# A change to a kernel

A Trainium2 kernel in raw Bass. Each change is traced through the code before it is run; then its result is given, and at the end why.

## The inputs

From the reference program:

~~~python
D_MODEL = 1024
BATCH = 1
SEQ = 256
DEPTH = 2
CHUNK = 64
N_MEM = 256
EPS = 1e-6
MASK_VALUE = -1e30
D_MIX = D_MODEL
HG_HEADS = 4
HG_DIM = D_MIX // 4 // HG_HEADS
D_A = HG_HEADS * HG_DIM
D_B = D_MIX // 4
CONV_W = 3
CONV_GROUPS = 4
D_C = D_MIX - D_A - D_B
MLA_HEADS = 8
MLA_V = D_C // MLA_HEADS
MLA_NOPE = 64
MLA_ROPE = 32
Q_LORA = D_MODEL // 4
KV_LORA = D_MODEL // 8
ROPE_THETA = 10000.0
Q_BLOCK = 128
SPLIT_SIZES = (D_A, D_A, D_A, D_A, D_B, D_B, D_B, Q_LORA, KV_LORA, MLA_ROPE)
D_IN = 4 * D_A + 3 * D_B + Q_LORA + KV_LORA + MLA_ROPE
XA_HEADS = 4
XA_DIM = D_MODEL // XA_HEADS
N_GROUPS = 4
EXPERTS_PER_GROUP = 8
N_EXPERTS = N_GROUPS * EXPERTS_PER_GROUP
TOP_K = 2
D_EXPERT = D_MODEL // 4
kernel_name = 'hybrid_chunk_causal_block'
~~~

The reference program's inputs, by name, type and shape:

~~~text
x: float32 [1, 256, 1024]
mem: float32 [1, 256, 1024]
positions: int32 [1, 256]
norm_mix: float32 [2, 1024]
w_in: float32 [2, 1024, 2208]
hgrn_lower_bounds: float32 [2, 256]
hgrn_norm: float32 [2, 64]
conv_w: float32 [2, 3, 256]
conv_norm: float32 [2, 256]
mla_q_norm: float32 [2, 256]
mla_w_uq: float32 [2, 256, 768]
mla_kv_norm: float32 [2, 128]
mla_w_ukv: float32 [2, 128, 1024]
mla_out_norm: float32 [2, 512]
w_out: float32 [2, 1024, 1024]
norm_cross: float32 [2, 1024]
norm_mem: float32 [2, 1024]
xa_wq: float32 [2, 1024, 1024]
xa_wk: float32 [2, 1024, 1024]
xa_wv: float32 [2, 1024, 1024]
xa_wo: float32 [2, 1024, 1024]
norm_ffn: float32 [2, 1024]
router_group_w: float32 [2, 1024, 4]
router_group_b: float32 [2, 4]
router_expert_w: float32 [2, 4, 1024, 8]
router_expert_b: float32 [2, 4, 8]
expert_w_gate: float32 [2, 32, 1024, 256]
expert_w_up: float32 [2, 32, 1024, 256]
expert_w_down: float32 [2, 32, 256, 1024]
final_norm: float32 [1024]
~~~

## The kernel

This version passes the check below. Parts that the changes do not touch are left out, as marked.

~~~python
from contextlib import ExitStack
import numpy as np
import concourse.bass as bass
from concourse import mybir
F32 = mybir.dt.float32
I32 = mybir.dt.int32
U8 = mybir.dt.uint8
U32 = mybir.dt.uint32
ALU = mybir.AluOpType
ACT = mybir.ActivationFunctionType
AX = mybir.AxisListType
P = 128
L = 2
S = 256
D = 1024
T = S // P
# ... lines 17 to 19 left out
EPS = 1e-6
# ... lines 21 to 28 left out
NE = NG * EG
# ... lines 30 to 32 left out
QUAD = 4
RING = 6
UNIT = 4096
# ... lines 36 to 38 left out
UNIT_DMAS = 1
LOADED = 16 * UNIT_DMAS
# ... lines 41 to 51 left out
UNIT_NUMBER = {unit[0]: n for n, unit in enumerate(UNITS)}
KEYS_VALUES = [unit[0] for unit in UNITS[:8]]
FIRST_KEYS_VALUES = KEYS_VALUES[:7]
OTHERS = [unit[0] for unit in UNITS[8:]]
OTHERS.insert(OTHERS.index("out0"), "xv3")
# ... lines 57 to 60 left out
UNIT_AT = [0]
# ... lines 62 to 64 left out
UNITS_PER_QUAD = 6
STEP_UNITS = QUADS_PER_STEP * UNITS_PER_QUAD
DRAIN = 6
EARLY = 6
EARLY_QUAD = 1
EARLY_ORDER = ((2, 0, 1, 3, 4), (0, 1, 5, 3, 2, 4))
assert STEP_UNITS % RING == 0
MOE_STEPS = NE // QUAD // QUADS_PER_STEP
EXPERT_UNITS = NE // QUAD * UNITS_PER_QUAD
PARTED = [EXPERT_UNITS - 3, EXPERT_UNITS - 2, EXPERT_UNITS - 1]
# ... lines 75 to 86 left out
def place_units(lay):
    buffers, last_in_ring, last_in_early = {}, [-1] * RING, []
    first_early = (EARLY_QUAD + 1) * UNITS_PER_QUAD - len(EARLY_ORDER[lay])
    for at, unit in enumerate(units_in_use_order(lay)):
        k = unit[1]
        if unit[0] == lay and first_early <= k < (EARLY_QUAD + 1) * UNITS_PER_QUAD:
            buffer = EARLY_ORDER[lay][k - first_early]
        elif unit[0] == lay and last_in_early and last_in_early[0][0] <= last_in_ring[0]:
            buffer = last_in_early.pop(0)[1]
        else:
            buffers[unit] = None
            last_in_ring = last_in_ring[1:] + [at]
            continue
        buffers[unit] = buffer
# ... lines 101 to 109 left out
    return next(n for n, use in enumerate(EARLY_USES) if use[:2] == (lay, k))
# ... lines 111 to 117 left out
def units_of_quads(lay, quads):
    return [unit for unit in units_in_use_order(lay) if unit[0] == lay and unit[1] // UNITS_PER_QUAD in quads or unit[0] != lay
            and next(q for q in NEXT_IN_QUAD if NEXT_IN_QUAD[q] == unit[1]) in quads]
def expert_ring_units(lay, quads):
    return [unit for unit in units_of_quads(lay, quads) if PLACED[lay][unit] is None]
RING_ORDER, LATER_ROUNDS_AT = [(0, name) for name in FIRST_KEYS_VALUES + OTHERS], []
# ... lines 124 to 129 left out
RING_AT = {unit: n for n, unit in enumerate(RING_ORDER)}
HALVED_BEHIND = ("xout1", 0)
SPARED = 1
KEPT = 3 * UNIT // 4
def refills_spared(n):
    return RING <= n < len(RING_ORDER) and RING_ORDER[n - RING][1] == SPARED
def halved(n):
    before = RING_ORDER[n - RING][1] if RING <= n < len(RING_ORDER) else None
    return HALVED_BEHIND.index(before) if before in HALVED_BEHIND else None
# ... lines 139 to 154 left out
def shape_tables():
# ... lines 156 to 169 left out
    half = ROPE // 2
# ... lines 171 to 177 left out
    put("eps", EPS)
# ... lines 179 to 184 left out
    return t, m.reshape(P, LEVELS * P)
# ... lines 186 to 214 left out
def hybrid_trunk(nc, tables, level_masks, a, out):
    with ExitStack() as ctx:
        def sb(name, shape, dt=F32, stack=ctx):
            return stack.enter_context(nc.sbuf_tensor(name, shape, dt))
        def sem(name):
            return ctx.enter_context(nc.semaphore(name))
        ring = [sb(f"ring{n}", [P, UNIT]) for n in range(RING)]
        early = [None] * EARLY
        early[4] = sb("early4", [P, UNIT])
        early[5] = sb("early5", [P, UNIT])
        h = early[4][:, 0:T * D].rearrange("p (t d) -> p t d", t=T)
        qT = early[4][:, T * D:UNIT].rearrange("p (t c s) -> p t c s", t=T, c=KC)
        oT = qT
        next_ahead = early[5][:, KC * S:UNIT].rearrange("p (c n) -> p c n", c=KC)
        memN = early[5][:, 0:KC * S].rearrange("p (c s) -> p c s", c=KC)
        result = early[5][:, 0:T * D].rearrange("p (t d) -> p t d", t=T)
        tab = sb("tab", [P, TABLE_W])
        lvmask = sb("lvmask", [P, LEVELS, P], U8)
        states = sb("states", [P, 3, 2, P])
        ptab = sb("ptab", [P, L, PARAM_W])
        w_rout = sb("w_rout", [P, KC, NG + NE])
        b_rout = sb("b_rout", [P, NG + NE])
        ropeT = sb("ropeT", [P, 2, S])
        def pm(lay, name):
            x, w = PARAMS[name]
            return ptab[:, lay, x:x + w]
# ... lines 241 to 247 stand in the diff
        nt = sb("nt", [P, 2])
        minus_half = sb("minus_half", [P, 2])
        mem_rs = sb("mem_rs", [P, 2])
        rounds_f = sb("rounds_f", [P, 1])
        rounds_i = sb("rounds_i", [P, 1], I32)
        def tb(name):
            x, w = TABLES[name]
            return tab[:, x:x + w]
        with ExitStack() as st:
            for n in (2, 3, 1, 0):
                early[n] = sb(f"early{n}", [P, UNIT], F32, st)
# ... lines 259 to 262 left out
        EARLY_REST = 2 * UNIT
# ... lines 264 to 295 left out
        with ExitStack() as st:
# ... lines 297 to 300 left out
            sel = sb("sel", [P, T, QUAD, SLOTS], F32, st)
            comb = sb("comb", [P, T, QUAD, SLOTS], F32, st)
# ... lines 303 to 312 left out
        bank = [ctx.enter_context(nc.psum_tensor(f"bank{n}", [P, 512], F32)) for n in range(8)]
        def sums(t, n):
            return bank[4 + 2 * t + n]
        counts = {"params": 32, "act_step": 0, "dve_step": 0, "sumsq": 13, "meansq": 6, "rstd0": 6, "normed": 6, "sig_q": 1,
# ... lines 317 to 322 left out
        M = {n: sem(n) for n in counts}
        def in_layer(lay, name, n):
            return lay * counts[name] + n
# ... lines 326 to 328 left out
        EXPERTS = [{n: sem(f"{n}{lay}") for n in of_experts} for lay in range(L)]
        LATER_ROUNDS = [{n: sem(f"later_{n}{lay}") for n in [n for n in of_experts if n not in ("rounds", "m_scatter")] + ["places_moved"]} for lay in range(L)]
        h_moved = sem("h_moved")
        h_back = sem("h_back")
        next_gained = sem("next_gained")
        unit_in = [sem(f"unit_in{n}") for n in range(RING)]
        early_in = [sem(f"early_in{n}") for n in range(EARLY)]
        unit_free = sem("unit_free")
        early_free = sem("early_free")
        half_free = sem("half_free")
        half_in = [sem(f"half_in{n}") for n in range(len(HALVED_BEHIND))]
        ahead_in = sem("ahead_in")
# ... lines 341 to 347 stand in the diff
        masks_in = spare_in = sem("masks_then_spare_in")
        positions_in = refill_in = sem("positions_then_refill_in")
        mem_sumsq = sem("mem_sumsq")
        mem_meansq = sem("mem_meansq")
        mem_rstd = sem("mem_rstd")
        mem_gained = sem("mem_gained")
        mem_scaled = sem("mem_scaled")
        rows_turned = sem("rows_turned")
        x_ready = sem("x_ready")
        rope_step = sem("rope_step")
        angles = sem("angles")
# ... lines 359 to 373 left out
        def _(sp):
# ... lines 375 to 377 left out
            def expert_unit(lay, k, dst):
                return dst[:, :], expert_units[bass.ds(lay * EXPERT_UNITS + k, 1)].rearrange("u p x -> p (u x)")
            def load_early(lay, n):
                behind = len(EARLY_ORDER[lay]) - EARLY_ORDER[lay].index(n)
                dst, src = expert_unit(lay, (EARLY_QUAD + 1) * UNITS_PER_QUAD - behind, early[n])
                sp.dma_start(dst, src).then_inc(early_in[n], 16)
            def load_quarter_early(lay, n, quarter):
                behind = len(EARLY_ORDER[lay]) - EARLY_ORDER[lay].index(n)
                dst, src = expert_unit(lay, (EARLY_QUAD + 1) * UNITS_PER_QUAD - behind, early[n])
                x = slice(quarter * UNIT // 4, (quarter + 1) * UNIT // 4)
                sp.dma_start(dst[:, x], src[:, x]).then_inc(early_in[n], 16)
            def static_unit(base, n):
# ... lines 390 to 392 left out
                if before == "in_b" and of == 0:
                    k = UNIT_NUMBER[NEXT_AHEAD]
                    src = fixed_units[1:2, UNIT_AT[k]:UNIT_AT[k + 1]].rearrange("l (p x) -> p (l x)", p=P)
                    sp.dma_start(next_ahead.rearrange("p c n -> p (c n)"), src).then_inc(ahead_in, 16)
# ... lines 397 to 406 left out
                if before == 0:
# ... lines 408 to 412 left out
                    dst, src = expert_unit(of, SPARED, ring[RING_AT[of, SPARED] % RING])
                    sp.dma_start(yy[:, :], src[:, KEPT:UNIT]).then_inc(spare_in, 16)
                    dst, src = expert_unit(of, RING_ORDER[RING_AT[of, SPARED] + RING][1], ring[RING_AT[of, SPARED] % RING])
                    sp.dma_start(dst[:, KEPT:UNIT], src[:, KEPT:UNIT]).then_inc(refill_in, 16)
                if halved(n) is not None:
                    sp.wait_ge(half_free, len(HALVED_BEHIND) * of + halved(n) + 1)
                    dst, src = expert_unit(lay, name, ring[slot])
                    sp.dma_start(dst[:, 0:UNIT // 2], src[:, 0:UNIT // 2]).then_inc(half_in[halved(n)], 16)
                    sp.wait_ge(unit_free, base + (n + 1))
                    sp.dma_start(dst[:, UNIT // 2:UNIT], src[:, UNIT // 2:UNIT]).then_inc(unit_in[slot], 16)
# ... lines 423 to 431 left out
                if isinstance(name, int):
                    dst, src = expert_unit(lay, name, ring[slot])
                    if name == SPARED or before == SPARED:
                        dst, src = dst[:, 0:KEPT], src[:, 0:KEPT]
                else:
                    k = UNIT_NUMBER[name]
                    dst = ring[slot][:, 0:unit_width(k)]
                    src = fixed_units[lay:lay + 1, UNIT_AT[k]:UNIT_AT[k + 1]].rearrange("l (p x) -> p (l x)", p=P)
                sp.dma_start(dst, src).then_inc(unit_in[slot], 16)
            def load_again(lay, k):
                n = early_buffer(lay, k)
# ... lines 443 to 451 stand in the diff
                for unit in units_of_quads(lay, quads):
                    if PLACED[lay][unit] is None:
                        static_unit(base, RING_AT[unit])
                    elif unit[1] >= (EARLY_QUAD + 1) * UNITS_PER_QUAD:
                        load_again(lay, unit[1])
            def step_units(base, lay, j):
                for u in range(STEP_UNITS):
                    slot = (LATER_ROUNDS_AT[lay] + u) % RING
                    sp.wait_ge(unit_free, base + (LATER_ROUNDS_AT[lay] + u + 1))
                    dst, src = expert_unit(lay, j * STEP_UNITS + u, ring[slot])
                    sp.dma_start(dst, src).then_inc(unit_in[slot], 16)
            sp.wait_ge(unit_free, 1)
            first = fixed_units[0, UNIT_AT[0]:UNIT_AT[1]].rearrange("(p h x) -> p h x", p=P, h=2)
            for n in range(2):
                half = slice(n * KC // 2 * S, (n + 1) * KC // 2 * S)
                sp.dma_start(memN.rearrange("p c s -> p (c s)")[:, half], a["mem_turned"][:, half]).then_inc(memT_in[n], 16)
                sp.dma_start(ring[0][:, half], first[:, n]).then_inc(part_in[0] if n == 0 else unit_in[0], 16)
# ... lines 469 to 473 left out
            sp.dma_start(h[:, :, :], a["x"].rearrange("b (t p) d -> p (b t) d", p=P)).then_inc(x_in, 16)
# ... lines 475 to 501 left out
        def _(pe):
# ... lines 503 to 520 left out
            def wait_number(base, n):
                pe.wait_ge(unit_in[n % RING], base + LOADED * (n // RING + 1))
            def wait_unit(base, name, of=None):
                wait_number(base, RING_AT[lay if of is None else of, name])
            def transposes(prefix, src, t, halves=(0, 1)):
                pe.wait_ge(M["normed"], in_layer(lay, "normed", {"mix": 0, "cross": 2}[prefix] + t + 1))
                for n in halves:
                    o = begin(f"{prefix}_xt{2 * t + n}")
                    for c in range(4):
                        mm = pe.transpose(o[:, c * P:c * P + P], src[:, t, 4 * n + c], ident)
# ... lines 531 to 565 left out
            def fill_keys(of, name, base, mem):
                if of and name == NEXT_AHEAD:
                    pe.wait_ge(ahead_in, LOADED)
# ... lines 569 to 604 left out
            def unit_memory(base, n, buffer, loads):
                if buffer is None:
                    if halved(n) is not None:
                        pe.wait_ge(half_in[halved(n)], LOADED * (lay + 1))
                    if refills_spared(n):
                        pe.wait_ge(refill_in, LOADED * (lay + 2))
                    wait_number(base, n)
                    return ring[n % RING]
                pe.wait_ge(early_in[buffer], LOADED * loads)
# ... lines 614 to 630 left out
            def up_spared(w):
                spared = yy.rearrange("p (e f) -> p e f", e=QUAD)
                pe.wait_ge(spare_in, LOADED * (lay + 2))
                for half in range(2):
                    for e in range(QUAD):
                        mm = pe.matmul(bank[2][32 * e:32 * e + 32, half * FE:half * FE + FE], xT[:, 2 * SPARED + 1, 32 * e:32 * e + 32],
                                       spared[:, e] if half else w[:, e, 0, 1], start=False, stop=False, tile_position=(0, 32 * e))
                return mm
            def up(E, q, base, units, free_before, part=range(4), first=False, parted=False):
                for n in part:
                    number, buffer, loads = units[n]
                    if first and n == 0:
                        pe.wait_ge(M["half_kept"], in_layer(lay, "half_kept", 3))
                    elif n % 2 == 0 or first:
                        pe.wait_ge(E["xt_ready"], q * 2 + (n // 2 + 1))
                    w = unit_memory(base, number, buffer, loads).rearrange("p (c w e f) -> p e w c f", e=QUAD, w=2, c=2)
                    for c in range(2):
                        if parted and c == 1:
                            pe.wait_ge(part_in[0], LOADED * (lay + 2))
                        if first and n == SPARED and c == 1:
                            mm = up_spared(w)
                            continue
                        for e in range(QUAD):
                            mm = pe.matmul(bank[2][32 * e:32 * e + 32, :], xT[:, 2 * n + c, 32 * e:32 * e + 32],
                                           w[:, e, :, c], start=(n == 0 and c == 0), stop=(n == 3 and c == 1), tile_position=(0, 32 * e))
                        if first and n == 0 and c == 0:
                            mm.then_inc(half_free, 1)
                        if n == 0 and c == 0 and free_before is not None:
                            pe.wait_ge(E["m_down"], q * 2)
                            pe.sem_inc(free_before, 1)
                    if n == 3:
                        mm.then_inc(E["m_up"], 1)
                    else:
                        mm.then_inc(freed(buffer), 1)
            def turn(E, q, odd, free_up, behind_job=None):
                pe.wait_ge(E["hid_ready"], q + 1)
                if behind_job is not None:
                    free_unit(behind_job, 1)
                pe.sem_inc(free_up, 1)
                of_hid, of_comb = bank[2][:, 256 - 256 * odd:512 - 256 * odd], bank[2][:, 256 * odd:256 * odd + 256]
                for c in range(2):
                    pe.transpose(of_hid[:, c * P:c * P + P], hid[:, c * P:c * P + P], ident)
                pe.wait_ge(E["comb_written"], q + 1)
                for t in range(T):
# ... lines 675 to 681 stand in the diff
                    number, buffer, loads = units[n]
                    if next_gathered:
                        pe.wait_ge(E["xt_ready"], (q + 1) * 2 + (n + 1))
                    w = down_view(unit_memory(base, number, buffer, loads))
                    for c in range(2):
                        for e in range(QUAD):
                            mm = pe.matmul(bank[n][32 * e:32 * e + 32, :], turned[:, 2 + c, 32 * e:32 * e + 32], w[:, e, c],
                                           start=(c == 0), stop=(c == 1), tile_position=(0, 32 * e))
                        if n == 0 and c == 0 and behind_job is not None:
                            free_unit(behind_job, 1)
                        if n == 1 and c == 0:
# ... lines 693 to 697 left out
                mm = pe.matmul(sums(t, n)[:, :], turned[:, 4 * odd + t], yy[:, n * 512:n * 512 + 512],
                               start=False, stop=False, skip_group_check=True)
                if "m_scatter" in E:
                    mm.then_inc(E["m_scatter"], 1)
            def scatter(E, q, odd, t):
                for n in range(2):
                    add_rows(E, q, odd, t, n)
            def last_quarter(E, units, j):
                q = QUADS - 1
                number, buffer, loads = units[j // 2]
                w = down_view(unit_memory(None, number, buffer, loads))
# ... lines 709 to 714 stand in the diff
                    if j == 2 and c == 0:
                        pe.wait_ge(E["m_down"], q * 2 + 2)
                        pe.sem_inc(freed(units[0][1]), 1)
                mm.then_inc(E["m_down"], 1)
            def add_last_quarter(E, j, t):
                q = QUADS - 1
                pe.wait_ge(E["ya_ready"] if j < 2 else E["yv_ready"], q + j % 2 + 1)
                x = slice(j % 2 * S, j % 2 * S + S)
                pe.matmul(sums(t, j // 2)[:, x], turned[:, 4 * (q % 2) + t], yy[:, j * S:j * S + S],
                          start=False, stop=True, skip_group_check=True).then_inc(E["m_scatter"], 1)
            def add_last_quarters(E, j):
                for t in range(T):
                    add_last_quarter(E, j, t)
            def last_down_and_scatter(E, units):
                pe.wait_ge(E["turned"], QUADS)
                last_quarter(E, units, 0)
                if lay == L - 1:
                    keep_busy(3, 4)
                last_quarter(E, units, 1)
                add_last_quarters(E, 0)
                if lay < L - 1:
                    last_quarter(E, units, 2)
                    add_last_quarters(E, 1)
                    last_quarter(E, units, 3)
                    add_last_quarters(E, 2)
                    add_last_quarters(E, 3)
# ... lines 741 to 751 stand in the diff
            def spread_rstd(n, diagonals):
                pe.matmul(bank[7][:, n * S:(n + 1) * S], tb("ones"), diagonals, start=True, stop=True).then_inc(rows_turned, 1)
            lay = 0
            pe.wait_ge(setup_done, 1)
            for _ in range(WARM_UP):
                pe.matmul(bank[7][:, 0:P], states[:, 0, 0], states[:, 0, 1], start=True, stop=True)
            o = begin("xk0")
            w = slot_view("xk0")
            for c in range(KC):
                if c % 2 == 0:
                    pe.wait_ge(mem_gained, c // 2 + 1)
                if c == 0:
                    pe.wait_ge(part_in[0], LOADED)
# ... lines 765 to 787 left out
            for lay in range(L):
                E = EXPERTS[lay]
# ... lines 790 to 841 left out
                for c in range(KC):
                    rows = slice(2 * ROPE * (c % 2), 2 * ROPE * (c % 2) + 2 * ROPE)
# ... lines 844 to 919 left out
                for n in range(2):
                    o = begin(f"ms{n}")
# ... lines 922 to 924 left out
                for n in range(4):
                    o = begin(f"ms{2 + n}")
# ... lines 927 to 951 left out
                for n in range(2):
                    o = begin(f"mo{n}")
                    for t in range(T):
                        for k in range(4):
                            hx = 4 * n + k
                            dst = o[64 * (k % 2):64 * (k % 2) + 64, (k // 2) * S + t * P:(k // 2) * S + (t + 1) * P]
                            for kt in range(t + 1):
                                mm = pe.matmul(dst, mV[:, kt, hx * MV:(hx + 1) * MV], mpt1[:, kt, hx] if t else mpt0[:, hx],
# ... lines 960 to 1080 left out
                keep_busy(2, 3)
# ... lines 1082 to 1096 left out
                def later_rounds(S, r):
                    with pe.If(r > 1):
                        with pe.Fori(MOE_STEPS, r * MOE_STEPS) as step:
                            base_j = pe.snap(ring_base)
                            pe.reg_add(ring_base, ring_base, LOADED * STEP_UNITS // RING)
# ... lines 1102 to 1162 left out
                keep_busy(3, 6)
                up(E, q, base, ups, None, (2,))
                up(E, q, base, ups, None, (3,), parted=True)
                if lay == L - 1:
                    keep_busy(3, 3)
                turn(E, q, q % 2, freed(ups[3][1]))
                if lay == L - 1:
                    keep_busy(3, 3)
# ... lines 1171 to 1174 left out
        def _(act):
# ... lines 1176 to 1179 left out
            def settle():
                act.wait_ge(M["act_step"], steps[0])
# ... lines 1182 to 1185 left out
            def last_sum_squares(junk):
                act.wait_ge(dve_emptied, emptied(lay, "xout2"))
                act.activation(junk[:, 0:D // 2], h[:, 1, 0:D // 2], ACT.Square, scale=D ** -0.5,
                               accum_out=ss[:, 2:3]).then_inc(M["sumsq"], 1)
                for half in range(2):
# ... lines 1191 to 1194 left out
                    x = slice(D // 2 + half * S, D // 2 + (half + 1) * S)
                    act.activation(junk[:, x], h[:, 1, x], ACT.Square, scale=D ** -0.5,
                                   accum_out=ss[:, 4 - half:5 - half]).then_inc(M["sumsq"], 1)
            def sum_squares(src, junk, t, ready=None):
                for n in range(2):
                    if ready:
                        act.wait_ge(dve_emptied, emptied(lay, f"{ready}{2 * t + n}"))
                    half = slice(n * D // 2, (n + 1) * D // 2)
                    act.activation(junk[:, half], src[:, t, half], ACT.Square, scale=D ** -0.5,
                                   accum_out=ss[:, 2 * t + n:2 * t + n + 1]).then_inc(M["sumsq"], 1)
            def sum_squares_by_halves(junk):
                for n in range(2):
                    half = slice(n * D // 2, (n + 1) * D // 2)
                    for t in range(T):
                        act.activation(junk[:, t, half], h[:, t, half], ACT.Square, scale=D ** -0.5,
                                       accum_out=ss[:, 2 * t + n:2 * t + n + 1]).then_inc(M["sumsq"], 1)
            def first_rstd(k, t):
                act.wait_ge(M["meansq"], in_layer(lay, "meansq", k + t + 1))
                act.activation(nt[:, t:t + 1], ms[:, t:t + 1], ACT.Ln).then_inc(M["act_step"], tick())
                settle()
                act.activation(rs0[:, t:t + 1], nt[:, t:t + 1], ACT.Exp, scale=-0.5).then_inc(M["rstd0"], 1)
            def last_half_rstd():
                act.wait_ge(M["meansq"], in_layer(lay, "meansq", 6))
                act.wait_ge(M["sumsq"], in_layer(lay, "sumsq", 13))
                act.activation(nt[:, 1:2], ss[:, 3:4], ACT.Ln, bias=ms[:, 1:2]).then_inc(M["act_step"], tick())
                settle()
                act.activation(rs0[:, 1:2], nt[:, 1:2], ACT.Exp, scale=-0.5).then_inc(M["rstd0"], 1)
            def copy_out(name, dst, src=None, of=None):
                o = job(name, of)
                act.activation(dst, o[:, :] if src is None else src(o), ACT.Copy).then_inc(act_emptied, 1)
# ... lines 1225 to 1237 left out
            def group_rstd(name, dst, n, done):
                o = job(name)
                act.activation(dst, o[:, :], ACT.Ln, bias=tb("eps"), scale=1.0 / n).then_inc(act_emptied, 1)
                act.wait_ge(act_emptied, emptied(lay, name))
                act.activation(dst, dst, ACT.Exp, scale=-0.5).then_inc(done, 1)
# ... lines 1243 to 1253 left out
            for t in range(T):
                act.activation(vv[:, t], mrow[:, t], ACT.Square, accum_out=ss[:, t:t + 1]).then_inc(mem_sumsq, 1)
            act.wait_ge(mem_meansq, 1)
            act.activation(nt[:, :], ms[:, :], ACT.Ln).then_inc(mem_rstd, 1)
# ... lines 1258 to 1260 left out
            act.wait_ge(x_in, 16)
            for lay in range(L):
                E = EXPERTS[lay]
                row = slice(lay, lay + 1)
# ... lines 1265 to 1323 left out
                for n in range(2):
                    o = job(f"mk{n}")
                    for odd in range(2):
                        rows = slice(NOPE * odd, NOPE * odd + NOPE)
# ... lines 1328 to 1414 left out
                def sum_squares_of_sums(E, t, n, x, added, into):
                    act.wait_ge(E["m_scatter"], 4 * (QUADS - 1) + added)
                    act.activation(hn[:, t, 4 * n:4 * n + 4].rearrange("p c k -> p (c k)")[:, x], sums(t, n)[:, x], ACT.Square, scale=D ** -0.5,
                                   accum_out=ss[:, into:into + 1]).then_inc(M["sumsq"], 1)
# ... lines 1419 to 1428 left out
                for q in range(QUADS):
# ... lines 1430 to 1433 left out
                    if q + 1 == QUADS:
# ... lines 1435 to 1437 left out
                        both = slice(0, 2 * S)
                        for t in range(T):
                            sum_squares_of_sums(E, t, 0, both, T + t + 1, 2 * t)
                        if lay < L - 1:
                            for t in range(T):
                                sum_squares_of_sums(E, t, 1, both, 3 * T + t + 1, 2 * t + 1)
                    else:
                        first_outputs(E, q)
                    if q + 1 == DRAIN:
                        if lay == 0:
                            keep_memory(1, NEXT_IN_QUAD[q])
                        later_rounds(LATER_ROUNDS[lay])
# ... lines 1450 to 1461 stand in the diff
                act.activation(result[:, t, 0:D // 2], result[:, t, 0:D // 2], ACT.Copy, scale=rs[:, t:t + 1]).then_inc(first_scaled, 1)
        @block.vector
        def _(dve):
            steps = [0]
            def tick():
                steps[0] += 1
                return 1
            def settle():
                dve.wait_ge(M["dve_step"], steps[0])
            def st(i):
                i.then_inc(M["dve_step"], tick())
# ... lines 1473 to 1479 left out
            def mean_square(k, t):
                dve.wait_ge(M["sumsq"], in_layer(lay, "sumsq", 2 * (k + t + 1) if k else T + t + 1))
                dve.tensor_scalar(ms[:, t:t + 1], ss[:, 2 * t:2 * t + 1], ss[:, 2 * t + 1:2 * t + 2], EPS, ALU.add, ALU.add).then_inc(M["meansq"], 1)
                dve.wait_ge(M["meansq"], in_layer(lay, "meansq", k + t + 1))
                st(dve.tensor_scalar(minus_half[:, t:t + 1], ms[:, t:t + 1], -0.5, None, ALU.mult))
            def refine(k, t):
                col = slice(t, t + 1)
# ... lines 1487 to 1490 left out
                st(dve.scalar_tensor_tensor(rs[:, col], nt[:, col], 1.5, rs0[:, col], ALU.add, ALU.mult))
                settle()
            def norm_tile(dst, k, t):
                refine(k, t)
                dve.tensor_scalar(dst.rearrange("p (c k) -> p c k", c=KC), h[:, t].rearrange("p (k c) -> p c k", c=KC),
# ... lines 1496 to 1501 left out
            def add_bank(prefix, t, n):
                hx = h[:, t, 512 * n:512 * n + 512]
                gone(dve.tensor_tensor(hx, hx, job(f"{prefix}{2 * t + n}")[:, :], ALU.add))
# ... lines 1505 to 1529 left out
            dve.tensor_tensor(lb_tmp[:, 2], lb_tmp[:, 0], lb_tmp[:, 1], ALU.add).then_inc(setup_done, 1)
# ... lines 1531 to 1537 left out
            dve.tensor_tensor(lb_tmp[:, 2], lb_tmp[:, 0], lb_tmp[:, 1], ALU.add).then_inc(setup_done, 1)
# ... lines 1539 to 1541 left out
            dve.tensor_scalar(lb_tab[:, 1], lb_tab[:, 0], -1.0, 1.0, ALU.mult, ALU.add).then_inc(setup_done, 1)
            dve.wait_ge(setup_done, 12)
            dve.wait_ge(mem_sumsq, 2)
            dve.tensor_scalar(ms[:, :], ss[:, 0:T], 1.0 / D, EPS, ALU.mult, ALU.add).then_inc(mem_meansq, 1)
# ... lines 1546 to 1548 left out
            dve.tensor_tensor(nt[:, :], nt[:, :], ms[:, :], ALU.mult).then_inc(setup_done, 1)
            dve.wait_ge(setup_done, 14)
            dve.tensor_scalar(nt[:, :], nt[:, :], -0.5, 1.5, ALU.mult, ALU.add).then_inc(setup_done, 1)
# ... lines 1552 to 1568 left out
            dve.wait_ge(x_in, 16)
            for lay in range(L):
                E = EXPERTS[lay]
# ... lines 1572 to 1598 left out
                def inverse_of_one_more(x):
                    st(dve.tensor_scalar(x, x, 1.0, 3e38, ALU.add, ALU.min))
# ... lines 1601 to 1608 left out
                for ct in range(2):
                    st(dve.tensor_scalar(dl[:, ct], dl[:, ct], lb_tab[:, 1, lay, ct:ct + 1], lb_tab[:, 0, lay, ct:ct + 1], ALU.mult, ALU.add))
# ... lines 1611 to 1613 left out
                dve.tensor_scalar(flat(kh), flat(dl), -1.0, 1.0, ALU.mult, ALU.add).then_inc(M["fgate"], 1)
# ... lines 1615 to 1618 left out
                for ct in range(2):
                    st(dve.tensor_tensor_scan(bcum[:, ct], tb("restart"), dl[:, ct], 0.0, ALU.mult, ALU.add))
# ... lines 1621 to 1681 left out
                for k in (1, 2):
                    for ct in range(2):
                        st(dve.scalar_tensor_tensor(cy[:, ct, k:], cu[:, ct, 0:S - k], w_conv[:, 2 - k, ct:ct + 1], cy[:, ct, k:], ALU.mult, ALU.add))
# ... lines 1685 to 1689 left out
                for odd in range(2):
                    rows = slice(2 * ROPE * odd, 2 * ROPE * odd + 2 * ROPE)
# ... lines 1692 to 1706 left out
                for odd in range(2):
                    for pair in range(2):
                        lo = slice(64 * odd, 64 * odd + 64)
                        st(dve.tensor_copy(states[lo, 0, pair, lo], diag(o0, pair, odd)))
                for ch, (o, off) in ((1, (o1, 0)), (2, (o0, 2))):
                    settle()
                    for odd in range(2):
                        for pair in range(2):
                            lo = slice(64 * odd, 64 * odd + 64)
                            st(dve.scalar_tensor_tensor(states[lo, ch, pair, lo], states[lo, ch - 1, pair, lo],
                                                        small[lo, 48 + 4 * pair + ch:49 + 4 * pair + ch], diag(o, pair + off, odd), ALU.mult, ALU.add))
# ... lines 1718 to 1721 left out
                for odd in range(2):
                    rows = slice(NOPE * (1 - odd), NOPE * (1 - odd) + NOPE)
# ... lines 1724 to 1741 left out
                gone(dve.tensor_tensor(dv, dv, o[:, :].rearrange("p (c s) -> p c s", c=2)[:, :, CHUNK:S], ALU.add))
# ... lines 1743 to 1754 left out
                for t, mp in enumerate((mp0, mp1)):
                    keys = P * (t + 1)
                    per = 4 if t == 0 else 2
                    for n in range(2 if t == 0 else 4):
                        o = job(f"ms{n if t == 0 else 2 + n}")[:, :].rearrange("p (k s) -> p k s", k=per)
                        dst = mp[:, n * per:(n + 1) * per]
                        st(dve.tensor_scalar(dst[:, :, 0:keys - 64], o[:, :, 0:keys - 64], QK ** -0.5, None, ALU.mult))
                        dve.wait_ge(M["dve_step"], steps[0])
                        gone(dve.tensor_scalar(dst[:, :, keys - 64:keys], o[:, :, keys - 64:keys], QK ** -0.5, tb("chunkmask"), ALU.mult, ALU.add))
                    dve.wait_ge(dve_emptied, emptied(lay, f"ms{1 if t == 0 else 5}"))
# ... lines 1765 to 1826 left out
                def logits(t):
                    o = job(f"router{t}")
                    gone(dve.scalar_tensor_tensor(lg[:, t, PADS:], o[:, 0:NG + NE], rs[:, t:t + 1], b_rout[:, :], ALU.mult, ALU.add))
# ... lines 1830 to 1835 left out
                def choose(t):
# ... lines 1837 to 1839 left out
                    st(dve.tensor_tensor(own[:, t].rearrange("p (g e) -> p g e", g=NG), of_experts[:, t].rearrange("p (g e) -> p g e", g=NG),
                                         penalty[:, t].unsqueeze(2).broadcast_to([P, NG, EG]), ALU.add))
# ... lines 1842 to 1846 left out
                    dve.tensor_tensor(chosen[:, t], oh1[:, t], oh2[:, t], ALU.add).then_inc(M["r_chosen"], 1)
                def first_slots(t, written):
                    o = job(f"places{t}")
                    dve.tensor_tensor(sel[:, t], o[:, 0:QUAD].unsqueeze(2).broadcast_to([P, QUAD, SLOTS]),
                                      tb("slots").unsqueeze(1).broadcast_to([P, QUAD, SLOTS]), ALU.is_equal).then_inc(written, 1)
                def keep_places(t):
                    gone(dve.tensor_copy(place[:, t], job(f"places{t}")[:, 0:NE]))
                def add_last_bank():
                    o = job("xout3")
                    for half in range(2):
                        x = slice(D // 2 + half * S, D // 2 + (half + 1) * S)
                        dve.tensor_tensor(h[:, 1, x], h[:, 1, x], o[:, half * S:(half + 1) * S], ALU.add).then_inc(dve_emptied if half else M["half_kept"], 1)
                def keep_last_transposes():
                    for half, of in enumerate(("ffn_xt3", "xout3")):
# ... lines 1861 to 1864 left out
                        c = slice(4 + 2 * half, 6 + 2 * half)
# ... lines 1866 to 1870 left out
                dve.wait_ge(M["sumsq"], in_layer(lay, "sumsq", 11))
                st(dve.tensor_scalar(minus_half[:, 1:2], ss[:, 2:3], EPS, None, ALU.add))
                add_last_bank()
                settle()
                dve.wait_ge(M["sumsq"], in_layer(lay, "sumsq", 12))
                dve.tensor_tensor(ms[:, 1:2], minus_half[:, 1:2], ss[:, 4:5], ALU.add).then_inc(M["meansq"], 1)
                keep_last_transposes()
                dve.wait_ge(M["meansq"], in_layer(lay, "meansq", 6))
                dve.wait_ge(M["sumsq"], in_layer(lay, "sumsq", 13))
                st(dve.tensor_scalar(minus_half[:, 1:2], ss[:, 3:4], ms[:, 1:2], -0.5, ALU.add, ALU.mult))
# ... lines 1881 to 1886 left out
                ne = QUADS_PER_STEP * QUAD
                def slot_matrix(E, q, places, e):
                    dve.tensor_tensor(sel[:, :], places[:, :, e].unsqueeze(3).broadcast_to([P, T, QUAD, SLOTS]),
                                      tb("slots").unsqueeze(1).unsqueeze(1).broadcast_to([P, T, QUAD, SLOTS]),
                                      ALU.is_equal).then_inc(E["sel_written"], 1)
                def weighted_slots(E, q, e):
                    dve.wait_ge(E["sel_written"], q + 1)
                    dve.tensor_tensor(comb[:, :], sel[:, :], combine[:, :, e].unsqueeze(3).broadcast_to([P, T, QUAD, SLOTS]),
                                      ALU.mult).then_inc(E["comb_written"], 1)
                def experts(q):
                    return slice(q * QUAD, (q + 1) * QUAD)
# ... lines 1898 to 1902 left out
                def keep_first_inputs():
                    for done, count, c0, kept in ((M["half_done"], in_layer(lay, "half_done", 2), 0, M["half_kept"]), (E["m_gather"], 1, 2, E["xt_ready"]),
# ... lines 1905 to 1907 left out
                        c = slice(c0, c0 + 2)
# ... lines 1909 to 1933 left out
                st(dve.tensor_reduce(sum_g, exp_g, AX.X, ALU.add))
                dve.wait_ge(M["r_exp_e"], in_layer(lay, "r_exp_e", 2))
                st(dve.tensor_scalar(both, gap, 1.0, None, ALU.add))
# ... lines 1937 to 1946 left out
                for t in range(T):
                    st(dve.scalar_tensor_tensor(combine[:, t], oh1[:, t], w1[:, t:t + 1], oh2[:, t], ALU.mult, ALU.add))
# ... lines 1949 to 1951 left out
                def later_rounds(S):
                    r = dve.value_load(rounds_i[0:1, 0:1], min_val=1, max_val=8)
                    with dve.If(r > 1):
                        dve.tensor_copy(later_place[:, :, :], place[:, :, :]).then_inc(S["places_moved"], 1)
                        with dve.Fori(MOE_STEPS, r * MOE_STEPS) as step:
# ... lines 1957 to 1962 left out
                            for g in range(QUADS_PER_STEP):
                                q = step * QUADS_PER_STEP + (g - QUADS)
                                e = bass.ds(first + g * QUAD, QUAD)
# ... lines 1966 to 1972 left out
                def count_rounds():
# ... lines 1974 to 1978 left out
                    st(dve.tensor_reduce(rounds_f[:, :], over, AX.X, ALU.add))
# ... lines 1980 to 1984 left out
                for q in range(QUADS):
# ... lines 1986 to 1997 left out
                    else:
                        keep_last_quarter(E, 2)
                        if lay == L - 1:
                            dve.wait_ge(last_gain_in, 32)
                            for t in range(T):
                                dve.wait_ge(M["sumsq"], in_layer(L, "sumsq", t + 1))
                                st(dve.tensor_tensor(result[:, t, 0:D // 2], sums(t, 0)[:, :], last_gain[0], ALU.mult))
                        keep_last_quarter(E, 3)
                    if q + 1 == DRAIN:
                        later_rounds(LATER_ROUNDS[lay])
                        slot_matrix(E, DRAIN, place, experts(DRAIN))
                        weighted_slots(E, DRAIN, experts(DRAIN))
# ... lines 2010 to 2020 stand in the diff
                st(dve.tensor_scalar(nt[:, col], rs0[:, col], rs0[:, col], minus_half[:, col], ALU.mult, ALU.mult))
                settle()
                st(dve.scalar_tensor_tensor(rs[:, col], nt[:, col], 1.5, rs0[:, col], ALU.add, ALU.mult))
                settle()
                dve.sem_inc(last_rstd, 1)
                dve.scalar_tensor_tensor(result[:, t, D // 2:D], sums(t, 1)[:, :], rs[:, col], last_gain[1], ALU.mult, ALU.mult).then_inc(second_scaled, 1)
        @block.gpsimd
        def _(pool):
            pool.memset(ropeT[0:64, 0], 1.0).then_inc(rotary_ready, 1)
            pool.wait_ge(rotary_ready, 1)
            pool.memset(ropeT[64:128, 1], 1.0).then_inc(rotary_ready, 1)
# ... lines 2032 to 2046 left out
def reduced_angles(engine, step, dst, positions, angle, turns, part_of, frequency, quarter, halfpi):
    step(engine.tensor_copy(angle, positions))
    step(engine.tensor_scalar(angle, angle, frequency, None, ALU.mult))
    step(engine.tensor_scalar(turns, angle, 1.0 / (2 * np.pi), quarter, ALU.mult, ALU.add))
    step(engine.tensor_scalar(turns, turns, 12582912.0, None, ALU.add))
    step(engine.tensor_scalar(turns, turns, 12582912.0, None, ALU.subtract))
    src = angle
    for part in (6.28125, 0.0019340515136718750, 2 * np.pi - 6.28125 - 0.0019340515136718750):
        step(engine.tensor_scalar(part_of, turns, -float(part), None, ALU.mult))
        step(engine.tensor_tensor(dst, part_of, src, ALU.add))
        src = dst
    step(engine.tensor_scalar(dst, dst, halfpi, 3.1415925, ALU.add, ALU.min))
    step(engine.tensor_scalar(dst, dst, -3.1415925, None, ALU.max))
def pack_turned(x):
    return x.reshape(S, P, KC).transpose(1, 2, 0).reshape(P, KC * S)
def pack_params(a):
    def chunks(x, n):
        return x.reshape(L, n, P).transpose(2, 0, 1)
    parts = [a[n].reshape(L, P, KC).transpose(1, 0, 2) for n in ("norm_mix", "norm_cross", "norm_mem")]
    parts.append(chunks(a["norm_ffn"], KC))
    parts.append(np.concatenate([a["hgrn_norm"]] * (P // HD), axis=1).reshape(L, P, 1).transpose(1, 0, 2))
    parts += [chunks(a["conv_norm"], 2), chunks(a["mla_q_norm"], 2), chunks(a["mla_kv_norm"], 1), chunks(a["mla_out_norm"], 4)]
    parts.append(a["conv_w"].reshape(L, 3, 2, P).transpose(3, 0, 1, 2).reshape(P, L, 6))
    parts.append(chunks(a["hgrn_lower_bounds"], 2))
    return np.concatenate(parts, axis=2)
def pack_router(a):
    w = np.concatenate([a["router_group_w"], a["router_expert_w"].transpose(0, 2, 1, 3).reshape(L, D, NE)], axis=2)
    b = np.concatenate([a["router_group_b"], a["router_expert_b"].reshape(L, NE)], axis=1)
    return w.reshape(L, KC, P, NG + NE).transpose(0, 2, 1, 3).reshape(L, P, KC * (NG + NE)), b
def pack_fixed_units(a):
    half = ROPE // 2
# ... lines 2078 to 2081 left out
    q = a["mla_w_uq"].reshape(L, -1, MH // 2, 2, QK)
# ... lines 2083 to 2085 left out
    a["mla_w_uq"] = np.stack([even, odd], axis=3).reshape(L, -1, MH * QROWS)
    kv = a["mla_w_ukv"].reshape(L, -1, MH, NOPE + MV)
    a["mla_w_ukv"] = np.concatenate([kv[..., :NOPE].reshape(L, -1, MH * NOPE), kv[..., NOPE:].reshape(L, -1, MH * MV)], axis=2)
    out = np.empty((L, UNIT_AT[-1]), np.float32)
    for n, (name, w, n0, n1, rows) in enumerate(UNITS):
        x = a[w][:, :, n0:n1]
        rows_in = x.shape[1]
        if rows == "(p c)":
            x = x.reshape(L, P, rows_in // P, n1 - n0)
        else:
            x = x.reshape(L, rows_in // P, P, n1 - n0).transpose(0, 2, 1, 3)
        out[:, UNIT_AT[n]:UNIT_AT[n + 1]] = x.reshape(L, -1)
    return out
def pack_expert_units(a):
    nq = NE // QUAD
    out = np.empty((L, nq, UNITS_PER_QUAD, P, UNIT), np.float32)
# ... lines 2102 to 2108 stand in the diff
_PACKED = ["w_in", "mla_w_uq", "mla_w_ukv", "w_out", "xa_wq", "xa_wk", "xa_wv", "xa_wo",
           "expert_w_gate", "expert_w_up", "expert_w_down"]
def kernel(**inputs):
    import numpy as _np
    import concourse.bacc as _bacc
    from concourse import mybir as _mybir
    from concourse.bass_utils import run_bass_kernel_spmd as _run
    nc = _bacc.Bacc("TRN2", target_bir_lowering=False, num_devices=1, dynamic_dma_scratch_size=256)
    arrays, aps = {}, {}
    tables, level_masks = shape_tables()
    given = {n: inputs[n] for n in _INS}
# ... lines 2120 to 2135 left out
~~~

## The check

Each version is built for the chip and then run in the instruction-level simulator with its race detector on. The run must end, and the outputs must be finite and agree with the reference within bounds. A version can fail by a data race, a semaphore race, a deadlock, NaN or inf, wrong values, a read of memory that it has not written, or a refusal by the build. The simulator fills memory that was never written with NaN and refuses most reads of bytes that still belong to an earlier tile.

## Change 1, to the kernel above

~~~diff
--- before.py
+++ after.py
@@ -241,7 +241,7 @@
         lb_raw = ptab[:, :, PARAMS["lb_raw"][0]:PARAM_W]
         lb_tab = sb("lb_tab", [P, 2, L, 2])
         lb_tmp = sb("lb_tmp", [P, 4, 2])
-        ss = sb("ss", [P, 5])
+        ss = sb("ss", [P, 6])
         ms = sb("ms", [P, 2])
         rs0 = sb("rs0", [P, 2])
         rs = sb("rs", [P, 2])
@@ -341,7 +341,7 @@
         memT_in = [sem(f"memT_in{n}") for n in range(2)]
         part_in = [sem(f"part_in{n}") for n in range(len(PARTED))]
         mem_in = sem("mem_in")
-        x_in = sem("x_in")
+        x_in = last_chunk_in = sem("x_then_last_chunk_in")
         xT_in = sem("xT_in")
         tables_in = sem("tables_in")
         params_in = sem("params_in")
@@ -443,9 +443,10 @@
                 sp.wait_ge(early_free, early_freed_by(lay, k))
                 dst, src = expert_unit(lay, k, early[n])
                 if k in PARTED:
-                    for half in range(2):
-                        x = slice(half * UNIT // 2, (half + 1) * UNIT // 2)
-                        sp.dma_start(dst[:, x], src[:, x]).then_inc(part_in[PARTED.index(k)] if half else early_in[n], 16)
+                    cuts = (0, UNIT // 2, 3 * UNIT // 4, UNIT) if k == PARTED[-1] else (0, UNIT // 2, UNIT)
+                    for m in range(len(cuts) - 1):
+                        x = slice(cuts[m], cuts[m + 1])
+                        sp.dma_start(dst[:, x], src[:, x]).then_inc((early_in[n], part_in[PARTED.index(k)], last_chunk_in)[m], 16)
                 else:
                     sp.dma_start(dst, src).then_inc(early_in[n], 16)
             def quads_units(base, lay, quads):
@@ -675,7 +676,7 @@
                     mm = pe.transpose(of_comb[:, t * P:t * P + P], comb[:, t].rearrange("p e s -> p (e s)"), ident)
                 mm.then_inc(E["m_turn"], 1)
             def down_view(unit):
-                return unit.rearrange("p (h e c x) -> p e c h x", h=2, e=QUAD, c=2)
+                return unit.rearrange("p (h c e x) -> p e c h x", h=2, e=QUAD, c=2)
             def down(E, q, base, units, behind_job=None, next_gathered=False):
                 pe.wait_ge(E["turned"], q + 1)
                 for n in range(2):
@@ -709,6 +710,8 @@
                 if j % 2:
                     pe.wait_ge(part_in[1 + j // 2], LOADED * (lay + 1))
                 for c in range(2):
+                    if j == 3 and c == 1:
+                        pe.wait_ge(last_chunk_in, LOADED * (lay + 2))
                     for e in range(QUAD):
                         mm = pe.matmul(bank[j % 2][32 * e:32 * e + 32, 0:S], turned[:, 2 + c, 32 * e:32 * e + 32], w[:, e, c, j % 2],
                                        start=(c == 0), stop=(c == 1), tile_position=(0, 32 * e))
@@ -741,11 +744,9 @@
                 else:
                     last_quarter(E, units, 2)
                     add_last_quarters(E, 1)
-                    add_last_quarter(E, 2, 0)
                     last_quarter(E, units, 3)
-                    add_last_quarter(E, 2, 1)
-                    add_last_quarter(E, 3, 0)
-                    add_last_quarter(E, 3, 1)
+                    add_last_quarters(E, 2)
+                    add_last_quarters(E, 3)
             def keep_busy(into, n):
                 for _ in range(n):
                     pe.matmul(bank[into][:, 0:P], ident, tb("before"), start=True, stop=True)
@@ -1450,12 +1451,14 @@
             def last_tile_rstd(t):
                 if t == 0:
                     act.wait_ge(M["meansq"], in_layer(L, "meansq", 1))
-                act.wait_ge(M["sumsq"], in_layer(L, "sumsq", T + t + 1))
+                act.wait_ge(M["sumsq"], in_layer(L, "sumsq", 2 * T + t + 1))
                 act.activation(nt[:, t:t + 1], ss[:, 2 * t + 1:2 * t + 2], ACT.Ln, bias=ms[:, t:t + 1]).then_inc(M["act_step"], tick())
                 settle()
                 act.activation(rs0[:, t:t + 1], nt[:, t:t + 1], ACT.Exp, scale=-0.5).then_inc(M["rstd0"], 1)
             for t in range(T):
-                sum_squares_of_sums(EXPERTS[L - 1], t, 1, slice(0, 2 * S), 3 * T + t + 1, 2 * t + 1)
+                sum_squares_of_sums(EXPERTS[L - 1], t, 1, slice(0, S), 2 * T + t + 1, 4 + t)
+            for t in range(T):
+                sum_squares_of_sums(EXPERTS[L - 1], t, 1, slice(S, 2 * S), 3 * T + t + 1, 2 * t + 1)
                 last_tile_rstd(t)
             for t in range(T):
                 act.wait_ge(last_rstd, t + 1)
@@ -2010,11 +2013,14 @@
                         keep_inputs(E, DRAIN)
                         dve.wait_ge(E["comb_written"], DRAIN + 1)
                         slot_matrix(E, DRAIN + 1, place, experts(DRAIN + 1))
-            dve.tensor_scalar(ms[:, :], ss[:, 0:4:2], EPS, None, ALU.add).then_inc(M["meansq"], 1)
+            st(dve.tensor_scalar(ms[:, :], ss[:, 0:4:2], EPS, None, ALU.add))
+            dve.wait_ge(M["sumsq"], in_layer(L, "sumsq", 2 * T))
+            settle()
+            dve.tensor_tensor(ms[:, :], ms[:, :], ss[:, 4:6], ALU.add).then_inc(M["meansq"], 1)
             dve.wait_ge(M["meansq"], in_layer(L, "meansq", 1))
             for t in range(T):
                 col = slice(t, t + 1)
-                dve.wait_ge(M["sumsq"], in_layer(L, "sumsq", T + t + 1))
+                dve.wait_ge(M["sumsq"], in_layer(L, "sumsq", 2 * T + t + 1))
                 st(dve.tensor_scalar(minus_half[:, col], ss[:, 2 * t + 1:2 * t + 2], ms[:, col], -0.5, ALU.add, ALU.mult))
                 dve.wait_ge(M["rstd0"], in_layer(L, "rstd0", t + 1))
                 settle()
@@ -2102,7 +2108,7 @@
     for k, name in enumerate(("expert_w_gate", "expert_w_up")):
         x = a[name].reshape(L, nq, QUAD, 4, 2, P, FE).transpose(0, 1, 3, 5, 4, 2, 6)
         out.reshape(L, nq, UNITS_PER_QUAD, P, 2, 2, QUAD, FE)[:, :, 0:4, :, :, k] = x
-    x = a["expert_w_down"].reshape(L, nq, QUAD, 2, P, 2, 2, S).transpose(0, 1, 5, 4, 6, 2, 3, 7)
+    x = a["expert_w_down"].reshape(L, nq, QUAD, 2, P, 2, 2, S).transpose(0, 1, 5, 4, 6, 3, 2, 7)
     out[:, :, 4:6] = x.reshape(L, nq, 2, P, UNIT)
     return out.reshape(L * EXPERT_UNITS, P, UNIT)
 _INS = ["x", "mem", "positions", "final_norm"]
~~~

### Trace

1. The hunks in order.
 - `ss` grows from `[P, 5]` to `[P, 6]`.
 - `x_in` also becomes `last_chunk_in`, one semaphore with two names.
 - `load_again` cuts unit `PARTED[-1]` in three: 0:2048, 2048:3072, 3072:4096. They go to `early_in[n]`, `part_in[2]` and `last_chunk_in`.
 - `down_view` changes from `(h e c x)` to `(h c e x)`.
 - `last_quarter` waits on `last_chunk_in` at j == 3, c == 1.
 - In the last layer, quarter 3 is multiplied before both adds of quarter 2. Banks 0 and 1 and `sums(t, 1)` = bank 5 and bank 7 are involved.
 - ScalarE squares `sums(t, 1)` in two halves, into `ss` columns 4+t and 2t+1.
 - VectorE adds `ss[:, 4:6]` into `ms` and waits on shifted `sumsq` counts.
 - `pack_expert_units` swaps axes 2 and 3 of the down weights.

2. Does the packing match the view? The reshape gives axes L, nq, e, c, P, n, h, x. The transpose `(0, 1, 5, 4, 6, 3, 2, 7)` gives L, nq, n, P, h, c, e, x, and each unit row has 2·2·4·256 = 4096 elements. `"p (h c e x) -> p e c h x"` reads exactly that. `w[:, e, c]` is still [P, 2, 256], 512 columns. Both printed users, `down` and `last_quarter`, go through `down_view`. This closes.

3. Do the cuts cover the reads? j=3 reads h=1. Its c=0 part is elements 2048:3072, guarded by `part_in[1 + 3 // 2]` = `part_in[2]`. Its c=1 part is 3072:4096, guarded by the new wait. j=2 reads h=0, 0:2048, guarded by `early_in`. The whole-unit wait in `unit_memory` keeps its count, since `early_in[n]` still gets one 16. `PARTED[0]` and `PARTED[1]` keep two cuts, so the three-entry tuple is indexed only at 0 and 1. No fault here.

4. Can the shared semaphore be met by the wrong increment? x adds 16, layer 0's chunk brings 32, layer 1's brings 48. The waits are 16 at the start, then `LOADED * (lay + 2)` = 32 and 48. The chunk DMA follows `sp.wait_ge(early_free, ...)`, whose frees come after expert work. That work needs `h`, hence the `x_in` waits of ScalarE and VectorE. Layer 1's chunk comes after layer 0's `last_quarter(E, units, 3)`, since layer 1's work depends on it. Only one of the DMAs is in flight at a time. Closed for the printed waiters.

5. Scatter counts. `add_last_quarter` increments `m_scatter` once per call. The last-layer order is now (0,0), (0,1), (1,0), (1,1), (2,0), (2,1), (3,0), (3,1), counts 1 to 8 above `4 * (QUADS - 1)`. The bank n=0 squares wait for 3 and 4. The new first-half squares wait for `2 * T + t + 1` = 5 and 6, and the second halves for 7 and 8. Each count matches the columns it reads. The data bytes are right.

6. Sum counts. After 26 increments, the n=0 squares are 1 and 2, the first halves 3 and 4, the second halves 5 and 6. VectorE waits for `2 * T` = 4 before reading `ss[:, 4:6]`, with `settle()` between the two writes of `ms`. It then waits for 5 and 6 per tile. ScalarE waits for the same 5 and 6, and for `meansq`, which needs only 4, so no cycle forms. The total for tile 0 is columns 0, 4, 1; for tile 1 it is 2, 5, 3. Column 5 exists and is written before its read. The new VectorE operands are legal SBUF ones.

7. Does the new PE order block? `last_quarter(E, units, 3)` writes bank 1 after `add_last_quarters(E, 1)` waited `ya_ready` at q+2, so quarter 1 has been copied out. Quarter 2 sits in bank 0 and its copy does not depend on the moved adds. VectorE's `sumsq` waits between its copies of quarters 2 and 3 need scatter counts 3 and 4, issued before quarter 3. No deadlock.

8. Who else is in the bank while the first half is squared? ScalarE now reads `sums(0, 1)[:, 0:S]` once the scatter count is 5. That is bank 5, columns 0:256, all 128 partitions. PE next issues add (2,1) into bank 7, then add (3,0) into `sums(0, 1)[:, S:2S]`: bank 5 again, columns 256:512, all quadrants.

9. Is there an order between them? PE's only wait before add (3,0) is `yv_ready` at q+2. It comes from `keep_last_quarter(E, 3)`, preceded on VectorE by waits for `sumsq` 1 and 2, the n=0 squares. The first-half squares are `sumsq` 3 and 4. VectorE waits for 4 only after the loop, and PE never waits for it in the printed lines. The body of `keep_last_quarter` is left out, but it also serves quarter 2 and layer 0. If it waited for these squares at quarter 2 it would block, since they need quarter 2's adds. Nothing printed orders the square before the write.

10. Do disjoint columns save it? The Trainium skill's PSUM page says they do not: TensorE writing and ScalarE reading one bank and quadrant at once raises `PSUM_COLLISION`, even on disjoint columns. It asks for guards by bank × quadrant. Tile 1 has the same pair in bank 7: the square at count 6 against add (3,1).

11. Did the earlier version have this pair? No: it squared both halves of `sums(t, 1)` after count `3 * T + t + 1`, when PE had finished that bank. The n=0 squares wait for both quarters too. VectorE also reads `sums(t, 0)` only after `sumsq` t+1, so ScalarE has left that bank. The moved adds tighten the window: quarter 3's matmuls now precede adds (2,0) and (2,1), so its copy can be ready and add (3,0) can follow soon after the square begins.

12. Weighing. Layout, cuts, semaphore totals and statistics hold. The unordered ScalarE read against the PE write in banks 5 and 7 is the one fault found. It is a conflict by bank rather than by bytes, so a check that compared only bytes would let it by, which leaves some doubt. The forecast is a PSUM bank conflict, first at bank 5 in the tail of the last layer.

Verdict before the run: it fails with a data race (chance of passing: 35 in 100).

### Result

The version failed with a data race.

~~~text
PsumBankConflict: PSUM bank conflict (core 0): Activation READ(bank5) and the earlier PE WRITE(bank5) both use PSUM bank 5, partitions 0-31, and nothing orders them: the earlier instruction is PE instruction #2717 and engine Activation is only synchronized with PE instructions through #2715.
Prior Instruction I-4525 :  PE Matmult wait:S[yv_ready1]>=9 out=[dt.float32@bank5_set+256:[[512, 128], [1, 256]]] in=[dt.float32@yy_set+768:[[1024, 128], [1, 256]], dt.float32@states_set+512:[[768, 128], [1, 128]]] start_tensor_calc=False stop_tensor_calc=True tile_size=(128, 128) tile_position=(0, 0)  update:S[m_scatter1]++1
Current Instruction I-5225 : ACT Activation wait:S[m_scatter1]>=33 out=[dt.float32@hn_set+512:[[2048, 128], [1, 256]], dt.float32@ss_set+4:[[6, 128], [1, 1]]] in=[dt.float32@bank5_set:[[512, 128], [1, 256]], 0, 0.03125, 0] func=ActivationFunctionType.Square  update:S[sumsq]++1
~~~

## Trying a fix

Steps 8 to 10 already found this. `m_scatter1` 33 is 4·7 + 5, the square of `bank5` columns 0:256. PE #2717, waiting for `yv_ready1` 9, is add (3,0) into columns 256:512. A repair must hold add (3,t) until first-half square t has ended, in both banks 5 and 7.

~~~diff
--- before.py
+++ after.py
@@ -747,5 +747,7 @@
                     last_quarter(E, units, 3)
                     add_last_quarters(E, 2)
-                    add_last_quarters(E, 3)
+                    for t in range(T):
+                        pe.wait_ge(M["sumsq"], in_layer(L, "sumsq", T + t + 1))
+                        add_last_quarter(E, 3, t)
             def keep_busy(into, n):
                 for _ in range(n):
~~~

First-half squares raise `sumsq` to 26 + 3 and 26 + 4, so waits for `T + t + 1` put each square before its bank's last add. Those squares need only scatter counts 5 and 6, issued before the waits, so no cycle forms. Later squares start at counts 7 and 8, and VectorE reads each bank after them. The remaining risk is the shared chunk semaphore or a left-out line that the first fault hid; it looks small. Chance of passing: 88 in 100.

The patched version passed the check.

The pass confirms that the two `sumsq` waits order each first-half square before add (3,t); the patched version was not run on a chip. The patch cures the fault. It gives up only the overlap of that add with the square, and keeps the cuts and early squares. "A repair must hold add (3,t)" is too strong: starting the square at `3 * T + t + 1` would order the pair too. The wait for tile 1 was not tested alone.

## Why change 1 failed

The rule comes from the message and from the Trainium skill's page "PSUM — Partial Sum Buffer": two engines in one bank and 32-partition quadrant must be ordered, whatever the columns. Before the change the squares of `sums(t, 1)` waited for `3 * T + t + 1`, the count of PE's last write there.

A chip would be exposed too: by that page an actual overlap raises `PSUM_COLLISION` and can give the reader wrong data (not run). The missing order allows that overlap without forcing it.

The trace in hindsight. The forecast was right. Steps 8 to 10 decided it. Step 9 overstates one thing: "PE's only wait before add (3,0) is `yv_ready` at q+2". Add (2,1), between the two, waits for `yv_ready` at q+1 = 8. Add (2,0) needed that value already, so it orders nothing more. Step 9 also leaned on the left-out body of `keep_last_quarter`; the message settles that nothing there orders the pair. It also settles step 12's doubt whether the check looks only at bytes: it reports by bank and partitions. The pair in bank 7 is likely faulty too, but no message names it. The patched version orders that pair as well.

To carry over. When a read of a PSUM bank is split so that one part starts on an earlier semaphore count, check every access by another engine to that bank and quadrant, reads included and even in other columns, for an order against the early read.
